# A change to a kernel

A Trainium2 kernel in raw Bass. Each change is traced through the code before it is run; then its result is given, and at the end why.

## The inputs

From the reference program:

~~~python
D_MODEL = 1024
BATCH = 1
SEQ = 1024
DEPTH = 1
DEC_BATCH = 8
DEC_SEQ = 8
PAST_LEN = 1024
PAGE_SIZE = 128
HEAD_DIM = 64
NSA_HEADS = 8
NSA_KV_HEADS = 2
NSA_GROUP = NSA_HEADS // NSA_KV_HEADS
NSA_W = NSA_HEADS * HEAD_DIM
NSA_KV_W = NSA_KV_HEADS * HEAD_DIM
CMP_LEN = 32
CMP_STRIDE = 16
CMP_HID = 128
SLC_BLOCK = 64
SLC_TOPK = 16
WINDOW = 512
RET_HEADS = 4
RET_W = RET_HEADS * HEAD_DIM
RET_CHUNK = 64
MEM_HEADS = 4
MEM_W = MEM_HEADS * HEAD_DIM
N_MEM = 256
MIX_W = NSA_W + RET_W + MEM_W
IN_SIZES = (NSA_W, 2 * NSA_KV_W, 2 * NSA_KV_W, 2 * NSA_KV_W, 3 * NSA_HEADS, NSA_W, RET_W, RET_W, RET_W, RET_W, MEM_W, MEM_W)
IN_W = 2 * NSA_W + 6 * NSA_KV_W + 3 * NSA_HEADS + 4 * RET_W + 2 * MEM_W
Q_BLOCK = 128
ROPE_BASE = 10000.0
EPS = 1e-6
NEG_INF = -1e30
SCALE = HEAD_DIM ** -0.5
kernel_name = 'hymba_nsa_retention_decoder_step'
_drawn_inputs = setup_inputs
def setup_inputs(seed: int = 0) -> dict:
    key = jax.random.key(seed)
    ks = jax.random.split(key, 24)
    f32 = jnp.float32
    nrm = lambda k, s, sc: jax.random.normal(k, s, f32) * sc
    n_pages = PAST_LEN // PAGE_SIZE
    n_used = DEC_BATCH * n_pages
    n_pool = n_used + n_used // 4
    wb = min(WINDOW, PAST_LEN)
    page_table = jax.random.permutation(ks[8], n_pool)[:n_used].reshape(DEC_BATCH, n_pages).astype(jnp.int32)
    return {
        'x_prompt': nrm(ks[0], (BATCH, SEQ, D_MODEL), 1.0),
        'mem_prompt': nrm(ks[1], (BATCH, N_MEM, D_MODEL), 1.0),
        'x_sample': nrm(ks[2], (DEC_BATCH, DEC_SEQ, D_MODEL), 1.0),
        'cache_nsa_cmp': nrm(ks[3], (DEPTH, n_pool, PAGE_SIZE, 2, NSA_KV_HEADS, HEAD_DIM), 1.0),
        'cache_nsa_slc': nrm(ks[4], (DEPTH, n_pool, PAGE_SIZE, 2, NSA_KV_HEADS, HEAD_DIM), 1.0),
        'cache_nsa_win': nrm(ks[5], (DEPTH, DEC_BATCH, wb, 2, NSA_KV_HEADS, HEAD_DIM), 1.0),
        'state_ret': nrm(ks[6], (DEPTH, DEC_BATCH, RET_HEADS, HEAD_DIM, HEAD_DIM), 1.0),
        'cache_mem': nrm(ks[7], (DEPTH, DEC_BATCH, N_MEM, 2, MEM_HEADS, HEAD_DIM), 1.0),
        'page_table': page_table,
        'ln_mix': 1.0 + nrm(ks[9], (DEPTH, D_MODEL), 0.05),
        'w_in': nrm(ks[10], (DEPTH, D_MODEL, IN_W), D_MODEL ** -0.5),
        'cmp_pe': nrm(ks[11], (DEPTH, 2, CMP_LEN, HEAD_DIM), 0.1),
        'cmp_w1': nrm(ks[12], (DEPTH, 2, CMP_LEN * HEAD_DIM, CMP_HID), (CMP_LEN * HEAD_DIM) ** -0.5),
        'cmp_b1': nrm(ks[13], (DEPTH, 2, CMP_HID), 0.02),
        'cmp_w2': nrm(ks[14], (DEPTH, 2, CMP_HID, HEAD_DIM), CMP_HID ** -0.5),
        'ret_gn': 1.0 + nrm(ks[15], (DEPTH, RET_W), 0.05),
        'ln_mem': 1.0 + nrm(ks[16], (DEPTH, D_MODEL), 0.05),
        'w_mem_kv': nrm(ks[17], (DEPTH, D_MODEL, 2 * MEM_W), D_MODEL ** -0.5),
        'w_out': nrm(ks[18], (DEPTH, MIX_W, D_MODEL), MIX_W ** -0.5),
        'ln_final': 1.0 + nrm(ks[19], (D_MODEL,), 0.05),
    }
def setup_inputs(seed=0):
    import zlib
    import numpy as np
    out = dict(_drawn_inputs(seed))
    spreads = {}
    factors = {'cache_nsa_cmp': 2.764,
     'cache_nsa_slc': 4.878,
     'cmp_pe': 5.637,
     'cmp_b1': 8.0,
     'ret_gn': 4.299,
     'cache_mem': 3.24}
    for name, (base, spread) in spreads.items():
        noise = np.random.default_rng([zlib.crc32(name.encode()), seed]).standard_normal(out[name].shape)
        drawn = base * np.exp(spread * noise) if base else spread * noise
        out[name] = jnp.asarray(drawn.astype(out[name].dtype))
    for name, factor in factors.items():
        out[name] = (out[name] * factor).astype(out[name].dtype)
    return out
~~~

## The kernel

This version passes the check below. Parts that the changes do not touch are left out, as marked.

~~~python
import numpy as np
import concourse.bass as bass
from concourse import mybir
F32 = mybir.dt.float32
F32R = mybir.dt.float32r
BF16 = mybir.dt.bfloat16
I32 = mybir.dt.int32
ALU = mybir.AluOpType
ACT = mybir.ActivationFunctionType
AX = mybir.AxisListType
D = 1024
T = 1024
# ... lines 13 to 16 left out
HD = 64
QT = T // 128
NT = QT + 1
# ... lines 20 to 22 left out
KT = D // 128
# ... lines 24 to 27 left out
CHUNKS = [(0, 512, 256), (0, 768, 256), (0, 1816, 256), (0, 2072, 256), (0, 2328, 256), (0, 1024, 280), (1, 0, 256), (0, 1304, 256),
          (1, 256, 256), (0, 256, 256), (0, 2840, 256), (0, 0, 256), (0, 1560, 256), (0, 2584, 256), (0, 3096, 256)]
NCH = len(CHUNKS)
LOG_G = np.log1p(-np.exp2(-5.0 - np.arange(4)))
def tile_rows(n):
    return NS_TOK if n == QT else 128
def tile_col(n):
    return 128 * n if n <= QT else T + NS_TOK + 128 * (n - NT)
def constants():
    f = np.float32
    c = {}
    c["c_ident"] = np.eye(128, dtype=f)
# ... lines 40 to 46 left out
    rb, rs = r // 64, r % 8
    new = []
    for p in range(4):
        j = np.arange(64)
        new.append(np.where((j[None, :] // 8 == 2 * p + rb[:, None]) & (j[None, :] % 8 <= rs[:, None]), 0.0, NEG))
    winh = np.where(np.arange(8)[None, :] <= rs[:, None], NEG, 0.0)
    c["c_mask"] = np.concatenate([causal, tail] + cmpm + new + [winh], axis=1).astype(f)
    half = HD // 2
    inv = (10000.0 ** (-np.arange(half) / half)).astype(f)
# ... lines 56 to 71 left out
    c["c_col"] = np.stack(dec + selkv + selh + selb + [rs], axis=1).astype(f)
    c["c_sum"] = ((r[:, None] // 32 == r[None, :] // 32) & (rs[:, None] == rs[None, :])).astype(f)
# ... lines 74 to 77 left out
M_W = M_WINH + 8
# ... lines 79 to 97 left out
def build(nc, io):
# ... lines 99 to 101 left out
    def S(name):
        if name not in sem:
            sem[name] = nc.alloc_semaphore(name)
        return sem[name]
# ... lines 106 to 108 left out
    mD = nc.dram_tensor("mix_scratch", [T + NS_TOK, D], F32, kind="Internal").ap()
    qD = nc.dram_tensor("q_scratch", [12 * HD, T], F32, kind="Internal").ap()
    pD = nc.dram_tensor("page_scratch", [NDB * NPG, NPG, 2], I32, kind="Internal").ap()
    x_rows = [io["x_prompt"][0, 128 * n:128 * n + 128, :] for n in range(QT)]
    x_rows += [io["x_sample"].rearrange("b s d -> (b s) d")]
    x_rows += [io["mem_prompt"][0, 128 * n:128 * n + 128, :] for n in range(2)]
# ... lines 115 to 123 left out
    ident = fix("ident", [128, 128])
# ... lines 125 to 130 left out
    OC = fix("OC", [128, NT, 256])
    oc_end = fix.at
    small = fix("small", [128, 160])
    gcol = fix("gcol", [128, 2 * KT])
    pt = fix("pt", [1, NDB * NPG], I32)
    rowi = [fix(f"rowi{i}", [128, NDB // 2], I32) for i in range(2)]
    rowf = fix("rowf", [128, NDB // 2])
    arena = fix.at
    WMAX = 280
    HST = 4
    ra = Region(nc, arena, "a_")
    wraw = [ra(f"wraw{i}", [128, 4 * WMAX]) for i in range(2)]
    whi = [ra(f"whi{i}", [128, KT, WMAX], F32R) for i in range(2)]
    wlo = [ra(f"wlo{i}", [128, KT, WMAX], F32R) for i in range(2)]
# ... lines 145 to 151 stand in the diff
    bank = lambda b, n=512: psum[:, 512 * b:512 * b + n]
    CTW = 260
    rc = Region(nc, z_at, "c_")
    w1hi = [None, rc("w1hi1", [128, 2, 8, 128], F32R)]
    w1lo = [None, rc("w1lo1", [128, 2, 8, 128], F32R)]
    cthi = [rc(f"cthi{i}", [128, 2, CTW], F32R) for i in range(2)]
    ctlo = [rc(f"ctlo{i}", [128, 2, CTW], F32R) for i in range(2)]
    assert rc.at >= x_end, (rc.at, x_end)
    w1hi[0] = rc("w1hi0", [128, 2, 8, 128], F32R)
    w1lo[0] = rc("w1lo0", [128, 2, 8, 128], F32R)
    g_at = rc.at
    G = rc("G", [128, 16, 2, 2, HD])
    g_end = rc.at
# ... lines 165 to 176 left out
    xsq = nc.alloc_sbuf_tensor_at("a_xsq", [128, D], F32, offset=g2_at)
# ... lines 178 to 212 left out
    zt = [rp(f"zt{i}", [128, D]) for i in range(2)]
# ... lines 214 to 223 left out
    maskb = rp("maskb", [128, M_W], BF16)
# ... lines 225 to 275 left out
    zs = ru("zs", [NS_TOK, D])
# ... lines 277 to 284 left out
    gf = rd("gf", [128, D])
    assert rd.at <= ident_at, (rd.at, ident_at)
    mt = [nc.alloc_sbuf_tensor_at(f"d_mt{i}", [128, D], F32, offset=at) for i, at in enumerate((qd0_at, qd1_at))]
# ... lines 288 to 290 left out
    xr = [rd(f"xr{i}", [128, D]) for i in range(2)]
    assert rd.at <= split_at + 4 * 12 * 128 * 4
    rd = Region(nc, ks_at, "d_")
    yt = [rd(f"yt{i}", [128, D]) for i in range(2)]
    yo = [rd(f"yo{i}", [128, D]) for i in range(2)]
# ... lines 296 to 322 left out
    ACT_CHUNKS = (5, 7, 12, 13, 14)
    MEM_CHUNKS = (6, 8)
    Q_CHUNKS = (11, 9, 10)
    def turned(j, t):
        return j in Q_CHUNKS and t < QT
    def turned_parts(j, t):
        return 128 * (t // 4), 256 * (t % 4)
    def trunk():
        jobs, steps, late = [], [], []
        def job(j, t):
            jobs.append((j, t))
            late.append(len(jobs) - 1)
            steps.append(("job", len(jobs) - 1))
# ... lines 336 to 352 stand in the diff
                job(0, n - 1)
            evict(2)
            if n == NT - 1:
                steps.append(("gather", 0))
# ... lines 357 to 366 stand in the diff
            sec = [("sec", a - 1)] if u else []
            fetch = [("gather", u + 1)] if u + 1 < NITEM else [("load_rc", 0)]
            groups += [[tr(0)], [tr(1), hid(0), tr(2), hid(1)] + sec, [tr(3), ("regroup", a + 1), hid(2), hid(3), ("gelu", a)], fetch, [tr(4)],
                       [tr(5), hid(4)], [tr(6), hid(5), ("sec", a)], [tr(7), hid(6)] + ([("regroup", a + 2)] if u + 1 < NITEM else []), [hid(7), ("gelu", a + 1)]]
        groups += [[], [("sec", NIDX - 1)], [("rrow", 0), ("r_init", 0), ("rope", 0)], [("rope", 1)], [], [("r_t", 0)], [("r_s", 0)]]
# ... lines 372 to 400 stand in the diff
    def evac_count(q, act):
        return sum(by_act(j) == act for j, _ in proj_jobs[:q + 1])
    def wait_evac(eng, q):
        act = by_act(proj_jobs[q][0])
        eng.wait_ge(S("h_evac_act") if act else S("h_evac_dve"), evac_count(q, act))
    last_job, first_job = {}, {}
    for q, (j, t) in enumerate(proj_jobs):
        last_job[j] = q
        first_job.setdefault(j, q)
    def wait_stored(eng, q):
        for i in range(HST):
            eng.wait_ge(S(f"h_out{i}"), 16 * len(range(i, q + 1, HST)))
    def load_raw(sp, m):
        if m >= 2 * len(ring):
            return
        (kind, j), half = ring[m // 2], m % 2
        if m >= 2:
            sp.wait_ge(S("w_split"), m - 1)
        if kind == "w":
            n = w_n[j]
            sp.dma_start(wraw[half][:, 0:4 * n].rearrange("p (k n) -> p k n", k=4), w_src[j][:, 4 * half:4 * half + 4, :]).then_inc(S(f"w_in{half}"), 16)
        else:
            sp.dma_start(wraw[half][:, 0:1024].rearrange("p (k h) -> p k h", k=8),
                         io["cmp_w1"][0, j].rearrange("(l k q) h -> q l k h", l=2, k=8)[:, half]).then_inc(S(f"w_in{half}"), 16)
    def split_views(e, half):
        kind, j = e
        if kind == "w":
            n, ks = w_n[j], slice(4 * half, 4 * half + 4)
            return wraw[half][:, 0:4 * n].rearrange("p (k n) -> p k n", k=4), whi[j % 2][:, ks, 0:n], wlo[j % 2][:, ks, 0:n]
        return wraw[half][:, 0:1024].rearrange("p (k h) -> p k h", k=8), w1hi[j][:, half], w1lo[j][:, half]
    def split_ops(m):
        return 4 if ring[m // 2][0] == "w" else 1
# ... lines 433 to 440 stand in the diff
                act.wait_ge(S("h_mm"), last_job[e[1] - 2] + 1)
            if half == 0 and e == ("c", 1):
                act.wait_ge(S("x_tr"), 2 * (NT + 2))
            raw, hi, _ = split_views(e, half)
            if e[0] == "w":
                for k in range(4):
# ... lines 447 to 454 stand in the diff
            if e[0] == "w":
                for k in range(4):
                    dve.wait_ge(S("w_hi"), before + k + 1)
                    ins = nc.vector.scalar_tensor_tensor(out=lo[:, k], in0=raw[:, k], scalar=split_gain(e, 4 * half + k), in1=hi[:, k].bitcast(F32), op0=ALU.mult, op1=ALU.subtract)
                ins.then_inc(S("w_split"), 1)
            else:
                dve.wait_ge(S("w_hi"), before + 1)
                nc.vector.tensor_tensor(lo, raw, hi.bitcast(F32), ALU.subtract).then_inc(S("w_split"), 1)
    def mm3_turned(out, j, k, t, first, last):
        c, tok = turned_parts(j, t)
        wh, wl = whi[j % 2][:, k, c:c + 128], wlo[j % 2][:, k, c:c + 128]
        hi, lo = xhi[:, k, tok:tok + 256], xlo[:, k, tok:tok + 256]
        nc.tensor.matmul(out, wh, hi, start=first, stop=False)
# ... lines 468 to 474 left out
            return nc.tensor.matmul(out, both, wl, start=False, stop=last)
        ch, cl = tile_col(t) + (NS_TOK if t > QT else 0), tile_col(t) - (NS_TOK if t > QT else 0)
        hi, lo = xhi[:, k, ch:ch + 128], xlo[:, k, cl:cl + 128]
        nc.tensor.matmul(out, hi, wh, start=first, stop=False)
        nc.tensor.matmul(out, hi, wl, start=False, stop=False)
        return nc.tensor.matmul(out, lo, wh, start=False, stop=last)
    def job_out(q):
        j, t = proj_jobs[q]
        return psum[0:tile_rows(t), 512 * (q % 4):512 * (q % 4) + w_n[j]]
    def x_src(n, g):
        return bank(4 + (2 * n + g) % 4).rearrange("p (k c) -> p k c", k=4)[:, :, 0:tile_rows(n)]
    def x_split(n, g, dst):
        at = tile_col(n) + (NS_TOK if n > QT and dst is xhi or n == QT and dst is xlo else -NS_TOK if n > QT else 0)
# ... lines 488 to 507 stand in the diff
                sp.wait_ge(S("x_ss"), NT + 2)
                sp.dma_start(pe_raw[:], io["cmp_pe"][0].rearrange("v (l q) d -> (v l) (q d)", q=2)).then_inc(S("c_const"), 16)
                for v in range(2):
                    sp.dma_start(b1[:, v:v + 1], io["cmp_b1"][0, v].rearrange("(h o) -> h o", o=1)).then_inc(S("c_const"), 16)
                sp.dma_start(w2[:], io["cmp_w2"][0].rearrange("v h d -> h v d")).then_inc(S("c_const"), 16)
            elif what == "gather" and n == NDB // 2:
                sp.wait_ge(S("c_regroup"), 4 * n)
                wait_stored(sp, last_job[0])
                sp.dma_start(G[0:64].rearrange("c p a k d -> c p (a k d)"),
                             hD[0:T, C_KVC:C_KVC + 256].rearrange("(c p) n -> c p n", p=16)).then_inc(S("g_new"), 16)
            elif what == "load_rc":
                sp.wait_ge(S("c_regroup"), 2 * NIDX)
# ... lines 520 to 537 left out
            elif what == "r_s_out":
# ... lines 539 to 543 left out
            elif what == "load_k":
                sp.wait_ge(S("r_done"), NT)
                sp.wait_ge(S("r_use"), NT)
# ... lines 547 to 556 left out
    def load_r(sp, n):
# ... lines 558 to 560 left out
        r = tile_rows(n)
# ... lines 562 to 572 left out
    def pool_trunk(pool):
# ... lines 574 to 576 left out
        pool.wait_ge(S("x_tr"), 6)
# ... lines 578 to 586 left out
        for what, n in b_steps:
# ... lines 588 to 593 left out
            elif what == "x_end":
                pool.wait_ge(S("x_tr"), 2 * (NT + 2))
                pool.wait_ge(S("x_ss"), NT + 2)
# ... lines 597 to 603 left out
            elif what == "ev":
                j, t = proj_jobs[n]
                r, w = tile_rows(t), w_n[j]
# ... lines 607 to 613 left out
                dst = new_mem[128 * (t - NT):128 * (t - NT) + 128, c:c + w] if j in MEM_CHUNKS else hD[128 * t:128 * t + r, c:c + w]
                pool.dma_start(dst, hst[n % HST][0:r, 0:w]).then_inc(S(f"h_out{n % HST}"), 16)
            elif what == "regroup":
# ... lines 617 to 619 left out
                if n == 0:
                    pool.wait_ge(S("x_ms"), NT + 2)
# ... lines 622 to 632 left out
            elif what == "r_z":
                pool.wait_ge(S("r_rt"), NT)
# ... lines 635 to 639 left out
                pool.wait_ge(S("r_rope"), NT)
# ... lines 641 to 643 left out
    def rope(pool, ch, n):
        r = tile_rows(n)
# ... lines 646 to 659 left out
    def rstd(t):
        return small[0:tile_rows(t), 48 + t:49 + t]
    def pe_trunk(pe):
        def project(q, ks=range(KT)):
# ... lines 664 to 666 left out
            for k in ks:
# ... lines 668 to 671 left out
                elif j in MEM_CHUNKS and q == first_job[j] and k == 0:
                    pe.wait_ge(S("x_lo"), 2 * (NT + 2))
# ... lines 674 to 679 left out
        def regions(c):
# ... lines 681 to 683 left out
            pe.wait_ge(S("c_lo"), c - 1) if c >= 2 else pe.wait_ge(S("x_lo"), 2 * (NT + 2))
            for j in range(4):
                kk, kv = 2 * g + j // 2, j % 2
                l = nc.tensor.transpose(bank(4 + c % 2)[:, 128 * j:128 * j + r], G2[0:r, kv, 2 * kk:2 * kk + 2, :], ident[0:r, 0:r])
            l.then_inc(S("c_tr"), 1)
        def hidden(c):
# ... lines 690 to 698 left out
            out, h, o = bank(6, n), cthi[c % 2], ctlo[c % 2]
# ... lines 700 to 713 left out
            h = hid[idx % 2]
            nb = 2 if u < NDB // 2 else 1
            for kv in range(2):
                if v == 0:
                    i = nc.tensor.matmul(psum[64 * kv:64 * kv + 64, 512 * 7:512 * 7 + 64 * nb], w2[:, 0], h[:, nb * kv:nb * kv + nb], start=True, stop=True)
                else:
                    for b in range(nb):
                        o = 512 * 7 + 128 * b + 64 * kv
                        i = nc.tensor.matmul(psum[0:64, o:o + 64], h[:, nb * kv + b], w2[:, 1], start=True, stop=True)
            i.then_inc(S("c_l2"), 1)
        pe.wait_ge(S("ident_in"), 16)
        pe.wait_ge(S("gain_in"), 32)
        nc.tensor.transpose(bank(7, 2 * KT), graw[:], ident[0:2 * KT, 0:2 * KT]).then_inc(S("gain_tr"), 1)
# ... lines 727 to 733 stand in the diff
                    i = 2 * n + g
# ... lines 735 to 741 stand in the diff
                pe.wait_ge(S("c_lo"), 4 * NIDX)
                for t in range(QT):
                    l = nc.tensor.transpose(bank(4 + t // 4)[:, 128 * (t % 4):128 * (t % 4) + 128], rstd(t).to_broadcast([128, 128]), ident[:])
                    if t % 4 == 3:
                        l.then_inc(S("rrow_tr"), 1)
            elif what == "job":
                project(n)
            elif what == "job_a":
                project(n, range(4))
            elif what == "job_b":
                project(n, range(4, KT))
            elif what == "tr":
                regions(n)
            elif what == "pe":
                pe.wait_ge(S("c_const"), 64)
                pe.wait_ge(S("x_lo"), 2 * (NT + 2))
                nc.tensor.transpose(bank(7, 32), pe_raw[:], ident[0:32, 0:32]).then_inc(S("c_pe"), 1)
# ... lines 759 to 764 left out
            elif what == "r_s":
# ... lines 766 to 768 left out
            elif what == "r_o2":
                pe.wait_ge(S("r_ns"), 1)
                r_states((6, 7)).then_inc(S("r_use"), 1)
            elif what == "ktr":
                pe.wait_ge(S(f"p_k{n // 2}"), 16)
                pe.wait_ge(S("r_done"), NT)
                if n == 4:
                    pe.wait_ge(S("p_klo"), 2)
                    for pr in range(2):
                        for m in range(2):
                            l = nc.tensor.transpose(bank(4)[:, 256 * pr + 128 * m:256 * pr + 128 * m + 128], Kmt[:, m, 128 * pr:128 * pr + 128], ident[:])
                else:
                    for j in range(4):
                        l = nc.tensor.transpose(bank(4 + n)[:, 128 * j:128 * j + 128], Ktok[:, n // 2, 4 * (n % 2) + j, :], ident[:])
                l.then_inc(S("p_ktr"), 1)
    def kv_count(idx):
        return idx + 1 + (idx >= NIDX - 2)
    def ct_views(c, dst):
        r = irows(item(c // 4)[0])
        return (dst[c % 2][:, :, 0:2 * r].rearrange("p k (v c) -> p k v c", v=2),
                bank(4 + c % 2).rearrange("p (k v c) -> p k v c", k=2, v=2)[:, :, :, 0:r])
    def pe_views(c, dst):
        v, g = c // 4, c % 4
        return dst[c % 2][:, :, 256:258], pe_t[:, 16 * v:16 * v + 16].rearrange("p (l k) -> p k l", l=2)[:, 2 * g:2 * g + 2, :]
    def k_views(n, kv):
        if n < 4:
            rows, ks = slice(64 * kv, 64 * kv + 64), slice(512 * (n % 2), 512 * (n % 2) + 512)
            other = slice(64 - 64 * kv, 128 - 64 * kv)
            return KS[rows, n // 2, kv, ks], KS[other, n // 2, kv, ks], psum[rows, 512 * (4 + n):512 * (4 + n) + 512]
# ... lines 798 to 806 stand in the diff
                nc.scalar.copy(x_split(n, g, xhi), x_src(n, g)).then_inc(S("x_hi"), 1)
        act.wait_ge(S("gain_tr"), 1)
        nc.scalar.copy(gcol[:], bank(7, 2 * KT)).then_inc(S("gain_col"), 1)
        act.wait_ge(S("gain_col"), 1)
# ... lines 811 to 820 stand in the diff
                nc.scalar.activation(small[0:r, 32 + n:33 + n], small[0:r, 16 + n:17 + n], ACT.Sqrt).then_inc(S("x_sd"), 1)
            elif what == "hl":
                hi(n)
            elif what == "rrow":
                act.wait_ge(S("c_kv"), kv_count(NIDX - 1))
# ... lines 826 to 833 stand in the diff
                if t == QT:
                    act.wait_ge(S("h_fold"), sum(by_act(k) and u == QT for k, u in proj_jobs[:n + 1]))
                    src = dst[:, 0:w_n[j]]
                else:
                    act.wait_ge(S("h_mm"), n + 1)
                    if n >= HST:
                        act.wait_ge(S(f"h_out{n % HST}"), 16 * (n // HST))
                act.wait_ge(S("x_rs"), NT + 2)
                if j == 5:
                    nc.scalar.activation(dst[:, 0:256], src[:, 0:256], ACT.Copy, scale=rstd(t)).then_inc(S("h_part"), 1)
                    nc.scalar.activation(dst[:, 256:280], src[:, 256:280], ACT.Sigmoid, scale=rstd(t)).then_inc(S("h_evac_act"), 1)
                else:
                    nc.scalar.activation(dst[:, 0:256], src, ACT.Silu, scale=rstd(t)).then_inc(S("h_evac_act"), 1)
# ... lines 847 to 858 left out
            elif what == "gelu":
# ... lines 860 to 867 left out
                nc.scalar.activation(hid[n % 2][:, 0:m, 0:63], bank(6, 64 * m).rearrange("p (g c) -> p g c", c=64)[:, :, 0:63],
                                     ACT.Gelu_apprx_tanh, bias=small[:, 64 + v:65 + v]).then_inc(S("c_gelu"), 1)
# ... lines 870 to 874 left out
            elif what == "r_t":
                r = tile_rows(n)
# ... lines 877 to 881 left out
                nc.scalar.copy(RT[n % 2][:, :, 0:r], bank(4).rearrange("p (i c) -> p i c", i=4)[:, :, 0:r]).then_inc(S("r_rt"), 1)
            elif what == "r_fin":
                act.wait_ge(S("r_ve"), 1)
                nc.scalar.activation(small[:, 116:152], small[:, 80:116], ACT.Sqrt).then_inc(S("r_sd"), 1)
            elif what == "qtr":
                act.wait_ge(S("p_q0"), 32)
                act.wait_ge(S("w_split"), 2 * len(ring))
                nc.scalar.copy(QA[0][:, 4 * n:4 * n + 4, :], qd[0][:, 4 * n:4 * n + 4, :]).then_inc(S("q0_hi"), 1)
            elif what == "ktr":
# ... lines 891 to 894 left out
    def dve_trunk(dve):
# ... lines 896 to 901 left out
        def keep(idx):
            u, v = item(idx)
            dve.wait_ge(S("c_l2"), idx + 1)
            if u < NDB // 2:
                if v == 0:
                    i = nc.vector.tensor_copy(KCs[:, 2 * u:2 * u + 2, :], bank(7, 128))
# ... lines 908 to 917 left out
        for what, n in b_steps:
            if what == "ss":
                r = tile_rows(n)
                dve.wait_ge(S("x_ss"), n + 1)
                nc.vector.tensor_scalar(small[0:r, 16 + n:17 + n], small[0:r, n:n + 1], 1.0 / D, EPS, ALU.mult, ALU.add).then_inc(S("x_ms"), 1)
                if n == 1:
                    dve.wait_ge(S("const_in"), 32)
                    dve.wait_ge(S("ident_in"), 16)
                    nc.vector.tensor_copy(identb[:], ident[:]).then_inc(S("identb"), 1)
            elif what == "rs":
                r = tile_rows(n)
                dve.wait_ge(S("x_sd"), n + 1)
                ch.step(nc.vector.reciprocal(small[0:r, 48 + n:49 + n], small[0:r, 32 + n:33 + n]))
                rsqrt_polish(dve, ch, small[0:r, 48 + n:49 + n], small[0:r, 16 + n:17 + n], small[0:r, 64 + n:65 + n])
# ... lines 932 to 939 stand in the diff
                if n >= HST:
                    dve.wait_ge(S(f"h_out{n % HST}"), 16 * (n // HST))
                dst, at = hst[n % HST][0:NS_TOK, 0:w_n[j]], 512 * (n % 4)
                ch.step(nc.vector.tensor_copy(dst, psum[NS_TOK:2 * NS_TOK, at:at + w_n[j]]))
                if by_act(j):
                    nc.vector.tensor_tensor(dst, dst, job_out(n), ALU.add).then_inc(S("h_fold"), 1)
                else:
                    ch.step(nc.vector.tensor_tensor(dst, dst, job_out(n), ALU.add))
                    nc.vector.tensor_scalar(dst, dst, rstd(QT), None, ALU.mult).then_inc(S("h_evac_dve"), 1)
            elif what == "ev" and not by_act(proj_jobs[n][0]):
                j, t = proj_jobs[n]
                dve.wait_ge(S("h_mm"), n + 1)
                if n >= HST:
                    dve.wait_ge(S(f"h_out{n % HST}"), 16 * (n // HST))
                dst = hst[n % HST][0:tile_rows(t), 0:w_n[j]]
# ... lines 955 to 969 left out
            elif what == "pe":
                dve.wait_ge(S("c_pe"), 1)
                nc.vector.tensor_copy(pe_t[:], bank(7, 32)).then_inc(S("c_pet"), 1)
            elif what == "gelu":
                u, v = item(n)
                if u == 0:
                    dve.wait_ge(S("c_mm"), 4 * n + 4)
                    nc.vector.tensor_tensor(small[:, 64 + v:65 + v], psum[:, 512 * 6 + 256:512 * 6 + 257], b1[:, v:v + 1], ALU.add).then_inc(S("c_bias"), 1)
# ... lines 978 to 982 left out
            elif what == "r_s":
# ... lines 984 to 987 left out
            elif what == "r_o2":
                rv.state(QT, (3,))
            elif what == "r_fin":
                rv.finish()
            elif what == "ktr":
# ... lines 993 to 996 left out
            elif what == "qtr":
                dve.wait_ge(S("q0_hi"), n + 1)
                dve.wait_ge(S("h_mm"), last_job[NCH - 2] + 1)
                nc.vector.tensor_tensor(QB[0][:, 4 * n:4 * n + 4, :], qd[0][:, 4 * n:4 * n + 4, :], QA[0][:, 4 * n:4 * n + 4, :].bitcast(F32), ALU.subtract).then_inc(S("q0_lo"), 1)
            elif what == "maskb":
                dve.wait_ge(S("p_m"), 16)
                nc.vector.tensor_copy(maskb[:], mraw[:]).then_inc(S("p_maskb"), 1)
    KV_BANKS = (5, 6, 4, 5)
    def r_transposes(pe, n):
        r = tile_rows(n)
# ... lines 1007 to 1013 left out
        for i in range(4):
            l = nc.tensor.transpose(bank(4)[:, 128 * i:128 * i + r], ro[n % 2][0:r, 128 * i:128 * i + 128], ident[0:r, 0:r])
        l.then_inc(S("r_tr"), 1)
    def r_scores(pe, n):
        r = tile_rows(n)
# ... lines 1019 to 1026 left out
    def r_output(pe, n):
        r = tile_rows(n)
# ... lines 1029 to 1051 left out
        else:
# ... lines 1053 to 1055 left out
            pe.wait_ge(S("r_at"), 2 * NT)
# ... lines 1057 to 1063 left out
    class retention_dve:
        def __init__(self, dve):
            self.dve, self.ch = dve, Link(dve, S("r_dve"))
        def start(self):
            dve = self.dve
            self.ch.step(nc.vector.memset(small[:, 80:116], 1.0))
# ... lines 1070 to 1072 left out
        def scores(self, n):
            dve = self.dve
            r = tile_rows(n)
# ... lines 1076 to 1084 left out
        def norm(self, n):
            dve, ch = self.dve, self.ch
            r = tile_rows(n)
# ... lines 1088 to 1090 left out
            mu, var = small[0:r, 152:156], small[0:r, 80 + 4 * n:84 + 4 * n]
# ... lines 1092 to 1097 left out
        def state(self, n, banks):
# ... lines 1099 to 1110 left out
            else:
                for g in banks:
                    if g == 3:
                        dve.wait_ge(S("r_use"), NT)
# ... lines 1115 to 1123 left out
        def finish(self):
            dve, ch = self.dve, self.ch
            v, sd, rs = small[:, 80:116], small[:, 116:152], small[:, 116:152]
            nc.vector.tensor_scalar(v, v, 1.0 / HD, EPS, ALU.mult, ALU.add).then_inc(S("r_ve"), 1)
            dve.wait_ge(S("r_sd"), 1)
            ch.step(nc.vector.reciprocal(rs, sd))
            rsqrt_polish(dve, ch, rs, v, small[:, 0:36])
            for n in range(NT):
                r = tile_rows(n)
                oc = OC[0:r, n].rearrange("p (h e) -> p h e", h=4)
                ch.step(nc.vector.tensor_tensor(oc, oc, rs[0:r, 4 * n:4 * n + 4].rearrange("p (h o) -> p h o", o=1).to_broadcast([r, 4, HD]), ALU.mult))
# ... lines 1135 to 1147 left out
    def softmaxes(v):
# ... lines 1149 to 1156 left out
        halves = [(base, n)] if n <= 512 else [(base, n // 2), (base + 512, n // 2)]
        if l % 4 < 2:
            return [(at, 6 * g + j, 0, h, 0, n, halves, 0)]
        return [(at, 6 * g + 2 + j, 1, h, k0, n, halves, 0), (at + 1, 6 * g + 4 + j, 2, h, 0, 64, [(base + 512 + 448, 64)], 640)]
    def tiles_of(v):
        return [(a, k, 128) for a, s in enumerate(softmaxes(v)) for k in range((s[5] + 127) // 128)]
    def sample_groups():
        groups = [[("t", ("sq",))]]
        for g in range(2):
            groups += [[("t", ("mk", b)), ("t", ("mk", b + 1))] for b in range(4 * g, 4 * g + 4, 2)]
            groups += [[("t", ("mq", g))], [("me", g)], [], [("t", ("mt", g))], [], [("t", ("mv", g)), *([("load_pair", 0)] if g == 1 else [])], [("store_mem", g)]]
        for p in range(NPAIR):
            groups += [[("t", ("sc", p))], [("ec", p)], [("nc", p)], [], [("t", ("si", p))]] + ([[]] if p == 0 else [])
            groups += [[("s2", p), ("t", ("kt", p, 4))], [("s3", p), ("t", ("kt", p, 5))]]
            groups += [[("t", ("sw", p))], [("mw", p), ("t", ("kt", p, 0))], [("ew", p), ("t", ("kt", p, 2))], [("t", ("ss", p, 0))],
                       [("t", ("kt", p, 1))], [("t", ("kt", p, 3))], [("t", ("ss", p, 1))], [("ms", p)], [("es", p)], [("t", ("st", p, 2))],
                       [("t", ("st", p, 3))], [("t", ("st", p, 0))], [("t", ("st", p, 1))], [("t", ("sv", p))] + ([("load_pair", p + 1)] if p + 1 < NPAIR else [("load_w", 0), ("load_w", 1)]),
                       [("store_pair", p)]]
        groups += [[("load_fin", 0)], [], [("fin", 0)], [], [], [], []]
        for m in range(4):
            groups += [[("w_hi", 2 * m)], [("w_lo", 2 * m)], [("w_hi", 2 * m + 1)], [("w_lo", 2 * m + 1)] + ([("load_w", m + 2)] if m < 2 else [])]
        return groups
    def schedule():
        chunks, steps, waiting, outs = [], [], [], []
# ... lines 1181 to 1209 left out
        groups = sample_groups()
# ... lines 1211 to 1220 left out
        for v in range(2):
            steps.extend([("qk", v), ("max", v), ("sm", v)])
        for v in range(NV):
            i, l = UNITS[v]
            if v + 2 < NV:
                steps.extend([("qk", v + 2), ("max", v + 2)])
# ... lines 1227 to 1247 left out
            for what, n in groups.pop(0) if v >= first and groups else []:
# ... lines 1249 to 1256 left out
            if v == NV - 8:
                steps.extend([("load_m", 0), ("load_m", 1)])
            if v >= NV - 2:
                d = v - (NV - 2)
                steps.append(("load_x", d))
                for part in range(2):
                    add(("x", d, part))
        assert not groups, len(groups)
        for d in range(NT):
            steps.append(("d", d))
            if d + 2 < NT:
# ... lines 1268 to 1273 left out
            if d + 2 < NT:
# ... lines 1275 to 1277 left out
            if d + 2 < NT:
                steps.append(("load_x", d + 2))
# ... lines 1280 to 1302 left out
    for what, n in p_steps:
# ... lines 1304 to 1321 left out
    def y_half(of, n, jj):
        return of[n % 2][0:tile_rows(D_ORDER[n]), 512 * jj:512 * jj + 512]
    def y_both(n):
        return yo[n % 2][0:tile_rows(D_ORDER[n]), :]
# ... lines 1326 to 1329 left out
    def sp_attend(sp):
# ... lines 1331 to 1354 left out
        for what, n in p_steps:
# ... lines 1356 to 1370 left out
            elif what == "load_w":
# ... lines 1372 to 1376 left out
            elif what == "load_m":
                t = D_ORDER[n]
                if n == 0:
                    sp.wait_ge(S("p_qs"), 3 * (QT - 1))
                    sp.wait_ge(S("s_mxo"), 16)
                    sp.dma_start(gf[:], io["ln_final"].rearrange("(o n) -> o n", o=1).to_broadcast([128, D])).then_inc(S("d_const"), 16)
# ... lines 1383 to 1385 left out
                sp.dma_start(mt[n % 2][0:tile_rows(t)], mD[128 * t:128 * t + tile_rows(t), :]).then_inc(S(f"d_m{n % 2}"), 16)
            elif what == "load_x":
# ... lines 1388 to 1392 left out
                sp.dma_start(xr[n % 2][0:tile_rows(t)], x_rows[t]).then_inc(S(f"d_x{n % 2}"), 16)
            elif what == "y" and n == NT - 1:
                sp.wait_ge(S("d_y"), 2 * n + 1)
                sp.dma_start(y_out(n, 0), y_half(yo, n, 0)).then_inc(S("y_last"), 16)
        for i in range(2):
            sp.wait_ge(S(f"y_out{i}"), 16 * len(range(i, NT - 1, 2)))
# ... lines 1399 to 1405 left out
    def pe_attend(pe):
# ... lines 1407 to 1412 left out
        def qk(v):
# ... lines 1414 to 1425 left out
            for _, _, b, h, k0, n, views, _ in softmaxes(v):
                for a, (at, w) in enumerate(views):
# ... lines 1428 to 1437 left out
                    nc.tensor.matmul(om, identb[:], maskb[:, m_at:m_at + om.shape[1]], start=fresh, stop=False, skip_group_check=True)
# ... lines 1439 to 1448 left out
        def mask_add(out, m_at):
            return nc.tensor.matmul(out, identb[:], maskb[:, m_at:m_at + out.shape[1]], start=False, stop=True, skip_group_check=True)
# ... lines 1451 to 1454 left out
        def transposes(c):
# ... lines 1456 to 1458 left out
            o = bank(4 + c % 3)
            if kind[0] == "p":
# ... lines 1461 to 1465 left out
                for j, (a, k, w) in enumerate(tiles):
                    at = sms[a][7] + 128 * k
                    l = nc.tensor.transpose(o[0:w, 128 * j:128 * j + 128], P[v % 2][:, at:at + w], ident[:])
            elif kind[0] == "o":
                n = kind[1]
                pe.wait_ge(S("p_ot"), n + 1)
                for j in range((numbers(BLOCKS[n][1]).stop - numbers(BLOCKS[n][1]).start) // 2):
                    l = nc.tensor.transpose(o[:, 128 * j:128 * j + 128], OT[:, 128 * j:128 * j + 128], ident[:])
            elif kind[0] == "x":
                _, d, part = kind
                r = tile_rows(D_ORDER[d])
                pe.wait_ge(S(f"d_m{d % 2}"), 16 * (d // 2 + 1))
                for j in range(4):
                    l = nc.tensor.transpose(o[:, 128 * j:128 * j + r], mt[d % 2][0:r, 512 * part + 128 * j:512 * part + 128 * j + 128], ident[0:r, 0:r])
            elif kind[0] == "sq":
                pe.wait_ge(S("s_const"), 96)
                for g in range(4):
                    nc.tensor.transpose(o[:, 64 * g:64 * g + 64], qs[:, g], ident[0:64, 0:64])
                for br in range(2):
                    nc.tensor.transpose(o[:, 256 + 64 * br:320 + 64 * br], kvn[0:NS_TOK, 256 * br:256 * br + 128], ident[0:64, 0:64])
                for pr in range(2):
                    l = nc.tensor.transpose(o[:, 384 + 64 * pr:448 + 64 * pr], qms[:, 128 * pr:128 * pr + 128], ident[0:64, 0:64])
            elif kind[0] == "mk":
                b = kind[1]
                pe.wait_ge(S(f"m_in{b // 4}"), 64)
                for pr in range(2):
                    for m in range(2):
                        l = nc.tensor.transpose(o[:, 256 * pr + 128 * m:256 * pr + 128 * m + 128], MKs[b // 4][:, b % 4, m, 128 * pr:128 * pr + 128], ident[:])
# ... lines 1494 to 1500 left out
            elif kind[0] == "mt":
                g = kind[1]
                pe.wait_ge(S("m_exp"), g + 1)
                for m in range(2):
                    l = nc.tensor.transpose(o[:, 128 * m:128 * m + 128], PM[:, 128 * m:128 * m + 128], ident[:])
# ... lines 1506 to 1511 left out
            elif kind[0] == "kt":
# ... lines 1513 to 1517 left out
                for j in range(4):
                    src = SG[:, k // 2, 4 * (k % 2) + j, 0:128] if k < 4 else WG[:, k - 4, j, 0:128]
                    l = nc.tensor.transpose(o[:, 128 * j:128 * j + 128], src, ident[:])
# ... lines 1521 to 1536 left out
            elif kind[0] == "ss":
# ... lines 1538 to 1540 left out
            elif kind[0] == "st":
                _, p, part = kind
                pe.wait_ge(S("s_exp"), 3 * p + (2 if part == 2 else 3))
                for j, (k, w) in enumerate(S_CHUNKS[part]):
                    l = nc.tensor.transpose(o[0:w, 128 * j:128 * j + 128], s_prob(k, w), ident[:])
# ... lines 1546 to 1608 left out
        for what, n in p_steps:
# ... lines 1610 to 1617 left out
    def pt_copy(eng, copy, c, sem):
# ... lines 1619 to 1627 left out
        copy(PTs[r % NPT][0:w, 0:128 * n], bank(4 + c % 3)[0:w, 0:128 * n]).then_inc(sem, 1)
    def sample_copy(eng, copy, c, sem):
        kind, src = p_chunks[c], bank(4 + c % 3)
# ... lines 1631 to 1649 left out
    def split_src(c):
        r = tile_rows(D_ORDER[p_chunks[c][1]])
        return bank(4 + c % 3).rearrange("p (j c) -> p j c", j=4)[:, :, 0:r]
# ... lines 1653 to 1660 left out
    def act_attend(act):
        nc.scalar.activation(small[:, 152:153], ident[:, 0:1], ACT.Exp).then_inc(S("p_table"), 1)
        act.wait_ge(S("h_mm"), len(proj_jobs))
        def sample_exp(p, j):
            act.wait_ge(S("s_nb"), 3 * p + j + 1)
            dst = (PC[:, 0:63], PW[:], PSl[:])[j]
            nc.scalar.activation(dst, dst, ACT.Exp, bias=snb[:, 4 + j:5 + j], scale=SCALE, accum_out=ssm[:, 4 + j:5 + j]).then_inc(S("s_exp"), 1)
        for what, n in p_steps:
            if what == "sm":
# ... lines 1670 to 1677 left out
                for s in softmaxes(v):
# ... lines 1679 to 1682 left out
                    nc.scalar.activation(dst, s_view(s), ACT.Exp, bias=nb[:, g % NNB:g % NNB + 1],
                                         accum_out=ssum[:, par[i], s[1]:s[1] + 1]).then_inc(S("p_exp"), 1)
# ... lines 1685 to 1698 left out
            elif what == "ot":
# ... lines 1700 to 1703 left out
                nc.scalar.copy(OT[:, 0:64 * (c.stop - c.start)], bank(7, 64 * (c.stop - c.start))).then_inc(S("p_ot"), 1)
# ... lines 1705 to 1711 left out
            elif what == "me":
                act.wait_ge(S("m_nb"), n + 1)
                nc.scalar.activation(PM[:], PM[:], ACT.Exp, bias=snb[:, n:n + 1], scale=SCALE, accum_out=ssm[:, n:n + 1]).then_inc(S("m_exp"), 1)
# ... lines 1715 to 1724 left out
            elif what == "y":
                r = tile_rows(D_ORDER[n])
                for jj in range(2):
# ... lines 1728 to 1730 left out
                    nc.scalar.activation(y_half(yo, n, jj), y_half(yt, n, jj), ACT.Square, accum_out=small[0:r, n + 80 * jj:n + 80 * jj + 1]).then_inc(S("d_ss"), 1)
                act.wait_ge(S("d_ms"), n + 1)
                nc.scalar.activation(small[0:r, 32 + n:33 + n], small[0:r, 16 + n:17 + n], ACT.Sqrt).then_inc(S("d_sd"), 1)
                if n == NT - 1:
                    act.wait_ge(S("d_y"), 2 * n + 2)
                    act.dma_start(y_out(n, 1), y_half(yo, n, 1)).then_inc(S("y_last"), 16)
    def dve_attend(dve):
# ... lines 1738 to 1756 left out
        def normalize(c):
# ... lines 1758 to 1765 left out
            nc.vector.tensor_tensor(Oi[n % 2][:, 0:n_g, :], bank(4 + c % 3, n_g * HD).rearrange("p (u d) -> p u d", d=HD),
# ... lines 1767 to 1771 left out
        def sample_chunk(c):
            kind, o = p_chunks[c], bank(4 + c % 3)
# ... lines 1774 to 1806 left out
            elif kind[0] == "ss":
# ... lines 1808 to 1823 left out
        for what, n in p_steps:
# ... lines 1825 to 1858 left out
            elif what == "ms":
                wait_chunk_read(dve, place["ss", n, 1])
# ... lines 1861 to 1867 left out
            elif what == "y":
                r = tile_rows(D_ORDER[n])
                if n == 0:
                    dve.wait_ge(S("d_const"), 16)
                v, v0 = small[0:r, 16 + n:17 + n], small[0:r, 96 + n:97 + n]
# ... lines 1873 to 1882 left out
                ch.step(nc.vector.tensor_scalar(v0, small[0:r, n:n + 1], 1.0 / D, EPS, ALU.mult, ALU.add))
                dve.wait_ge(S("d_ss"), 2 * n + 2)
                nc.vector.scalar_tensor_tensor(out=v, in0=small[0:r, 80 + n:81 + n], scalar=1.0 / D, in1=v0, op0=ALU.mult, op1=ALU.add).then_inc(S("d_ms"), 1)
                dve.wait_ge(S("d_sd"), n + 1)
                y = small[0:r, 48 + n:49 + n]
                ch.step(nc.vector.reciprocal(y, small[0:r, 32 + n:33 + n]))
                rsqrt_polish(dve, ch, y, v, small[0:r, 64 + n:65 + n])
# ... lines 1890 to 1925 left out
    def pool_attend(pool):
# ... lines 1927 to 1953 left out
        mixed = split = 0
        for what, n in p_steps:
            if what == "q":
                i, part = n
                split = 3 * q_rank[i] + part + 1
# ... lines 1959 to 1966 left out
            elif what == "t" and p_chunks[n][0] == "sq":
# ... lines 1968 to 1971 left out
                if split:
                    pool.wait_ge(S("p_qs"), split)
# ... lines 1974 to 1993 left out
            elif what == "y" and n < NT - 1:
# ... lines 1995 to 2027 left out
_OUTS = [("y_prompt", (1, T, D)), ("y_sample", (NDB, DS, D)),
# ... lines 2029 to 2033 left out
def kernel(**inputs):
# ... lines 2035 to 2037 left out
    arrays, io = {}, {}
    for name, a in {**inputs, **constants()}.items():
        a = np.ascontiguousarray(a)
        arrays[f"in_{name}"] = a
        io[name] = nc.dram_tensor(f"in_{name}", a.shape, mybir.dt.from_np(a.dtype), kind="ExternalInput").ap()
    for name, shape in _OUTS:
        io[name] = nc.dram_tensor(f"out_{name}", shape, F32, kind="ExternalOutput").ap()
# ... lines 2045 to 2047 left out
~~~

## The check

Each version is built for the chip and then run in the instruction-level simulator with its race detector on. The run must end, and the outputs must be finite and agree with the reference within bounds. A version can fail by a data race, a semaphore race, a deadlock, NaN or inf, wrong values, a read of memory that it has not written, or a refusal by the build. The simulator fills memory that was never written with NaN and refuses most reads of bytes that still belong to an earlier tile. The race detector takes semaphore waits and drains, with what follows from them, as order. Queue order serves between TensorE's matmuls and transposes, except in the row-tile case below; on another engine it does not order a compute instruction's write after an earlier compute instruction's read, whatever the distance. It also counts as data races, when nothing orders them, two engines on one PSUM bank and 32-partition quadrant, reads included; two matmuls from different row tiles of one tiling mode into one bank and quadrant; and two Pool instructions in which different Q7 cores both read or both write the same 16 partitions, the cores being counted from each operand's start partition. A wait on an engine's compute instruction covers its earlier compute instructions. Most reads of SBUF or PSUM bytes last written under another tensor's name are refused, padding included.

## Change 1, to the kernel above

~~~diff
--- before.py
+++ after.py
@@ -145,7 +145,8 @@
     hst_at = ra.at
     hst = [ra(f"hst{i}", [128, WMAX]) for i in range(HST)]
     z_at = ra.at
-    xraw = [ra(f"xraw{i}", [128, D]) for i in range(2)]
+    NX = 4
+    xraw = [ra(f"xraw{i}", [128, D]) for i in range(NX)]
     graw = ra("graw", [2 * KT, 128])
     x_end = ra.at
     psum = nc.alloc_psum_tensor("psum", [128, 8 * 512], F32)
@@ -336,17 +337,20 @@
         def evict(behind):
             while len(late) > behind:
                 steps.append(("ev", late.pop(0)))
-        steps.extend([("x", 0), ("split", ("w", 0)), ("hl", 0)])
+        steps.extend([("x", 0), ("split_a", ("w", 0)), ("hl", 0), ("split_b", ("w", 0))])
         jobs.append((0, 0))
         late.append(0)
         steps.extend([("job_a", 0), ("x", 1), ("job_b", 0), ("ss", 0), ("hl", 1), ("ss", 1)])
         for n in range(2, NT + 2):
             steps.append(("x", n))
+            steps.append(("hl", n))
             if n == 2:
-                steps.append(("split", ("w", 1)))
-            steps.extend([("hl", n), ("rs", n - 2), ("ss", n)])
+                steps.extend([("split_a", ("w", 1)), ("split_b", ("w", 1))])
+            if n == NT + 1:
+                steps.extend([("split_a", ("w", 2)), ("split_b", ("w", 2))])
+            steps.extend([("rs", n - 2), ("ss", n)])
             if n == 6:
-                steps.append(("split", ("c", 0)))
+                steps.extend([("split_a", ("c", 0)), ("split_b", ("c", 0))])
             if n >= 3:
                 job(1, n - 3)
             if n <= NT:
@@ -357,10 +361,9 @@
         steps.extend([("rs", NT), ("rs", NT + 1)])
         steps.append(("x_end", 0))
         steps.append(("regroup", 0))
-        steps.append(("split", ("w", 2)))
         evict(0)
         job(1, NT - 1)
-        groups = [[("pe", 0)], [("split", ("c", 1))]]
+        groups = [[("pe", 0)], [("split_a", ("c", 1)), ("split_b", ("c", 1))]]
         for u in range(NITEM):
             a, c = 2 * u, 8 * u
             tr, hid = (lambda k: ("tr", c + k)), (lambda k: ("hid", c + k))
@@ -372,29 +375,29 @@
         for n in range(NT):
             groups.append([("r_t", n + 1)] if n + 1 < NT else [("r_z", 0)])
             groups.append([("r_o", n)] + ([("load_r", n + 2), ("rope", n + 2)] if n + 2 < NT else [("r_bd_out", 0)] if n == QT - 1 else []))
-            groups.append([("r_s", n + 1)] if n + 1 < NT else [("r_o2", 0), ("r_fin", 0), ("r_s_out", 0), ("load_k", 0)])
+            groups.append([("r_s", n + 1)] if n + 1 < NT else [("r_o2", 0)])
             groups.append([])
-        groups += [[], [], [], [], [("ktr", 0), ("ktr", 1)], [("ktr", 2), ("ktr", 3)], [("ktr", 4), ("maskb", 0)], [("qtr", 0), ("qtr", 1)], [("qtr", 2)]]
+        groups += [[("r_fin", 0), ("r_s_out", 0), ("load_k", 0)], [], [], [], [], [("ktr", 0), ("ktr", 1)], [("ktr", 2), ("ktr", 3)], [("ktr", 4), ("maskb", 0)], [("qtr", 0), ("qtr", 1)], [("qtr", 2)]]
         fill = []
         for j in range(2, NCH):
             tiles = (NT, NT + 1) if j in MEM_CHUNKS else range(NT)
             for i, t in enumerate(tiles):
-                if j + 1 < NCH and i == (0 if j in MEM_CHUNKS else 5):
-                    steps.append(("split", ("w", j + 1)))
+                if j + 1 < NCH and i == (0 if j in MEM_CHUNKS else 2 if j + 1 == NCH - 1 else 5):
+                    steps.extend([("split_a", ("w", j + 1)), ("split_b", ("w", j + 1))])
                     fill.append((len(jobs) + 1, ("w", j + 1)))
                 job(j, t)
                 evict(2)
                 if groups:
                     group = groups.pop(0)
                     steps.extend(group)
-                    fill += [(len(jobs) + 1, e) for what, e in group if what == "split"]
+                    fill += [(len(jobs) + 1, e) for what, e in group if what == "split_b"]
                 while fill and fill[0][0] <= len(jobs):
                     steps.append(("load_w", fill.pop(0)[1]))
         evict(0)
         assert not groups, len(groups)
         return jobs, steps
     proj_jobs, b_steps = trunk()
-    ring = [e for what, e in b_steps if what == "split"]
+    ring = [e for what, e in b_steps if what == "split_b"]
     ring_at = {e: 2 * k for k, e in enumerate(ring)}
     def by_act(j):
         return j in ACT_CHUNKS
@@ -433,8 +436,8 @@
     def split_gain(e, k):
         at = (KT if CHUNKS[e[1]][0] else 0) + k
         return gcol[:, at:at + 1]
-    def split_hi(act, e):
-        for half in range(2):
+    def split_hi(act, e, halves):
+        for half in halves:
             m = ring_at[e] + half
             act.wait_ge(S(f"w_in{half}"), 16 * (m // 2 + 1))
             if half == 0 and e[0] == "w" and e[1] >= 2:
@@ -447,8 +450,8 @@
                     nc.scalar.activation(hi[:, k], raw[:, k], ACT.Copy, scale=split_gain(e, 4 * half + k)).then_inc(S("w_hi"), 1)
             else:
                 nc.scalar.copy(hi, raw).then_inc(S("w_hi"), 1)
-    def split_lo(dve, e):
-        for half in range(2):
+    def split_lo(dve, e, halves):
+        for half in halves:
             m = ring_at[e] + half
             before = sum(split_ops(i) for i in range(m))
             raw, hi, lo = split_views(e, half)
@@ -488,20 +491,21 @@
         return (xhi if n == QT else dst)[:, 4 * g:4 * g + 4, at:at + tile_rows(n)]
     def sp_trunk(sp):
         def load_x(n):
-            if n >= 2:
-                sp.wait_ge(S("x_tr"), 2 * (n - 1))
-                sp.wait_ge(S("x_ss"), n - 1)
-            sp.dma_start(xraw[n % 2][0:tile_rows(n), :], x_rows[n]).then_inc(S(f"x_in{n % 2}"), 16)
+            if n >= NX:
+                sp.wait_ge(S("x_tr"), 2 * (n - NX + 1))
+                sp.wait_ge(S("x_ss"), n - NX + 1)
+            sp.dma_start(xraw[n % NX][0:tile_rows(n), :], x_rows[n]).then_inc(S(f"x_in{n % NX}"), 16)
         load_x(0)
         load_raw(sp, 0)
         load_raw(sp, 1)
         load_x(1)
         sp.dma_start(colc[:], io["c_col"]).then_inc(S("const_in"), 16)
         sp.dma_start(pt[:], io["page_table"].rearrange("b p -> (b p)").rearrange("(a n) -> a n", a=1)).then_inc(S("const_in"), 16)
+        load_x(2)
         for what, n in b_steps:
-            if what == "x" and n + 2 < NT + 2:
-                load_x(n + 2)
-            elif what == "split" and n in (("w", 0), ("w", 1), ("c", 0), ("w", 2)) or what == "load_w":
+            if what == "x" and n + 3 < NT + 2:
+                load_x(n + 3)
+            elif what == "split_b" and n in (("w", 0), ("w", 1), ("c", 0), ("w", 2)) or what == "load_w":
                 load_raw(sp, ring_at[n] + 2)
                 load_raw(sp, ring_at[n] + 3)
             elif what == "x_end":
@@ -727,7 +731,7 @@
         for what, n in b_steps:
             if what == "x":
                 r = tile_rows(n)
-                pe.wait_ge(S(f"x_in{n % 2}"), 16 * (n // 2 + 1))
+                pe.wait_ge(S(f"x_in{n % NX}"), 16 * (n // NX + 1))
                 if n == 1:
                     pe.wait_ge(S("gain_col"), 1)
                 for g in range(2):
@@ -735,7 +739,7 @@
                     if i >= 4:
                         pe.wait_ge(S("x_lo"), i - 3)
                     for k in range(4):
-                        l = nc.tensor.transpose(bank(4 + i % 4)[:, 128 * k:128 * k + r], xraw[n % 2][0:r, 128 * (4 * g + k):128 * (4 * g + k) + 128], ident[0:r, 0:r])
+                        l = nc.tensor.transpose(bank(4 + i % 4)[:, 128 * k:128 * k + r], xraw[n % NX][0:r, 128 * (4 * g + k):128 * (4 * g + k) + 128], ident[0:r, 0:r])
                     l.then_inc(S("x_tr"), 1)
             elif what == "rrow":
                 pe.wait_ge(S("x_rs"), QT)
@@ -798,9 +802,9 @@
         rows, other = slice(64 * kv, 64 * kv + 64), slice(64 - 64 * kv, 128 - 64 * kv)
         return KM[rows, kv::2, :], KM[other, kv::2, :], psum[rows, 2048:2560].rearrange("p (h m) -> p h m", h=2)
     def act_trunk(act):
+        act.dma_start(ident[:], io["c_ident"]).then_inc(S("ident_in"), 16)
         act.dma_start(graw[0:KT], io["ln_mix"].rearrange("o (k p) -> (o k) p", p=128)).then_inc(S("gain_in"), 16)
         act.dma_start(graw[KT:2 * KT], io["ln_mem"].rearrange("o (k p) -> (o k) p", p=128)).then_inc(S("gain_in"), 16)
-        act.dma_start(ident[:], io["c_ident"]).then_inc(S("ident_in"), 16)
         def hi(n):
             for g in range(2):
                 act.wait_ge(S("x_tr"), 2 * n + g + 1)
@@ -811,10 +815,10 @@
         for what, n in b_steps:
             if what == "ss":
                 r = tile_rows(n)
-                act.wait_ge(S(f"x_in{n % 2}"), 16 * (n // 2 + 1))
+                act.wait_ge(S(f"x_in{n % NX}"), 16 * (n // NX + 1))
                 if n >= 1:
                     act.wait_ge(S("x_ss"), n)
-                nc.scalar.activation(xsq[0:r, :], xraw[n % 2][0:r, :], ACT.Square, accum_out=small[0:r, n:n + 1]).then_inc(S("x_ss"), 1)
+                nc.scalar.activation(xsq[0:r, :], xraw[n % NX][0:r, :], ACT.Square, accum_out=small[0:r, n:n + 1]).then_inc(S("x_ss"), 1)
             elif what == "rs":
                 r = tile_rows(n)
                 act.wait_ge(S("x_ms"), n + 1)
@@ -826,8 +830,8 @@
                 for g in range(2):
                     act.wait_ge(S("rrow_tr"), g + 1)
                     nc.scalar.activation(rrow[:, 512 * g:512 * g + 512], bank(4 + g), ACT.Copy, scale=SCALE).then_inc(S("rrow"), 1)
-            elif what == "split":
-                split_hi(act, n)
+            elif what in ("split_a", "split_b"):
+                split_hi(act, n, (int(what == "split_b"),))
             elif what == "ev" and by_act(proj_jobs[n][0]):
                 j, t = proj_jobs[n]
                 src, dst = job_out(n), hst[n % HST][0:tile_rows(t)]
@@ -932,8 +936,8 @@
                 nc.vector.tensor_copy(small[0:r, 64 + n:65 + n], small[0:r, 48 + n:49 + n]).then_inc(S("x_rs"), 1)
             elif what == "hl":
                 lo(n)
-            elif what == "split":
-                split_lo(dve, n)
+            elif what in ("split_a", "split_b"):
+                split_lo(dve, n, (int(what == "split_b"),))
             elif what == "ev" and proj_jobs[n][1] == QT:
                 j = proj_jobs[n][0]
                 dve.wait_ge(S("h_mm"), n + 1)
~~~

### Trace

**Step 1. Inventory, in the diff's order.**
- `NX = 4`: `xraw` goes from two to four [128, 1024] buffers; `graw` and `x_end` move up 8192 bytes.
- `trunk()` head: `split` becomes `split_a`, `split_b`, with `hl 0` between the halves of w0. `hl n` moves ahead of the w1 split, and w2 moves into n = NT+1 = 10.
- After the loop: the old w2 split is dropped and c1 is halved.
- Tail groups: `r_fin`, `r_s_out`, `load_k` go two groups later, and one group is added.
- Split of the last chunk: i = 2 instead of 5. `fill` and `ring` filter on `split_b`.
- `split_hi`, `split_lo` take `halves`.
- `load_x`: modulus NX, prefetch distance 3, semaphores `x_in0..3`.
- PE: `x_in`, `xraw` modulus. ACT: `ident` DMA first, `ss` modulus, split dispatch. DVE: split dispatch.

**Step 2. Does the larger `xraw` overlap something live?** Offsets from `z_at`: `xraw` 0 to 16384, `graw` 16384 to 16896. In `rc`, w1hi1 is 0 to 8192, w1lo1 8192 to 16384, cthi0 16384 to 18464, and ctlo1 ends at 24704. `assert rc.at >= x_end` compares 24704 with 16896 and holds. w1hi0, used from n = 6 while x tiles are live, starts at 24704. G starts at 41088. In `rc`, only w1hi1, w1lo1 and cthi0 overlay the x buffers.

**Step 3. Are those overlays ordered?** w1hi1 is written by ACT at split c1, after `act.wait_ge(S("x_tr"), 2 * (NT + 2))`, which covers all PE reads. ACT's own Square reads need completion too. `rs 10` waits `x_ms` 11, DVE raises that only after `x_ss` 11, and the step precedes c1. w1lo1 now lies on xraw2 and xraw3, which is new. DVE writes it after `dve.wait_ge(S("w_hi"), before + 1)`, an increment ACT makes behind those same waits, so the order carries over. cthi0 lies on `graw`, whose sole reader is the gain transpose. ACT waits `gain_tr` 1 before its loop and w1 data must pass through ACT before any region step, so that reader is finished.

**Step 4. The x ring.** The first loads, 0, 1, 2 and then 3 (at x 0), take fresh buffers. At x 1, `load_x(4)` waits `x_tr` 2 and `x_ss` 1: both transposes and the Square of tile 0. At x 4, `load_x(7)` waits 8 and 4, which is tile 3, in xraw3. At x 7, `load_x(10)` waits 14 and 7, which is tile 6, in xraw2. x 8 would be tile 11, excluded by `n + 3 < NT + 2`. Reads of tile 10 wait `x_in2` for 16 * 3, and tiles 2, 6, 10 give 48. Could a second DMA on `x_in0` meet the first wait? Tile 4 is issued only after PE and ACT have both passed their tile 0 waits, since `x_tr` and `x_ss` follow those. One transfer per semaphore is in flight, as the Trainium skill's DMA page demands.

**Step 5. Can SP block in a cycle?** SP order: x 0 load 3; split_b w0, raw 2 and 3 wait `w_split` 1 and 2; x 1 load 4; x 2 load 5; split_b w1, raw 4 and 5 wait 3 and 4. `w_split` 2 needs w0 half 1 and `hl 0`, hence only x 0 and raw 0, 1, all issued. `load_x(4)` needs `ss 0`, whose input is present. The w1 split comes after `hl 2` on ACT. That needs tile 2 (preloaded), `x_lo` 1 and 2 for its banks, and job_b 0, which needs w0. Nothing there needs a later SP step. At c0 (n = 6), raw 6 and 7 wait 5 and 6, while tiles 7, 8 and 9 were issued by x 6. No cycle closes.

**Step 6. Order of halves.** `ring` from `split_b` reads w0, w1, c0, w2, c1, w3 and onward, as before. m stays monotone on ACT and DVE because every a is followed by its own b with no other split between. Load m waits `w_split` m-1, exactly the completion of m-2 in the same `wraw` half. `before` depends on m only. For w0 the inserted `hl 0` touches `x_hi` and `x_lo`, not `w_hi`. PE's unprinted waits in `project` see the same `w_split` counts, 1 after half 0 and 2 after half 1.

**Step 7. w2 at n = 10.** It rewrites whi0 and wlo0. ACT waits `h_mm` for `last_job[0]`, which is job(0, 8), placed at n = 9 by `job(0, n - 1)`. On PE that job precedes x 10, and `hl 10` on ACT already needs x 10. So the wait can be met and the old readers are done. DVE's lo half goes through `w_hi`. Its raw data, 6 and 7, were requested at c0. SP then requests raw 8 and 9 for c1 after `w_split` 7 and 8, before `x_end`; nothing in the w2 split needs `x_end`. Next, `rs 8` on ACT needs `x_ms` 9 from `ss 8`, earlier on DVE. It closes.

**Step 8. PSUM banks at the start.** x 0 uses banks 4, 5; x 1 uses 6, 7 and waits `gain_col` 1 before bank 7 is overwritten. Jobs use banks 0 to 3. Moving the `ident` DMA only reorders transfers with separate `ident_in` and `gain_in` semaphores, and PE waits both in full.

**Step 9. Last chunk's split at i = 2.** For j = 13, w14 is placed after job(13, 1). It waits `last_job[12]`, two jobs back, whose bank needs an eviction four jobs earlier, already placed by `evict(2)`. whi0 is read by chunk 12 and next by 14, while chunk 13 uses whi1. Raw w14 comes with `load_w` of w13 in chunk 12. Its own `load_w` returns at `m >= 2 * len(ring)`.

**Step 10. Group count.** Job slots: 11 * 9 + 2 * 2 = 103. With five items, the groups are 2 + 40 + 7 + 36 + 10 = 95, so `assert not groups` holds. `r_o2` is slot 84 and `r_fin` slot 86. `qtr 0, 1` is slot 94, with job(13, 8) before it, and `qtr 2` is slot 95, beside job(14, 0). DVE's wait on `last_job[NCH - 2]` is met by slot 94's own job. ACT's `w_split` 2 * len(ring) is met by w14, split before slot 88.

**Step 11. Does delaying `r_fin` expose shared columns?** `finish` writes small 80:152 and scratch 0:36. `rstd` lives in 48:57, outside both, so evictions in between are safe. x statistics ended long before. `load_k` still waits `r_done` and `r_use`, and its consumers wait on their own `p_` semaphores. In `finish`, ACT's Sqrt waits `r_ve`, and DVE waits `r_sd`. The body of `load_k` and the placement of `qd` are left out; only its issue time moved, later.

**Step 12. Weighing.** No fault was found. The riskiest new access is DVE's w1lo1 write over xraw2 and xraw3. It is closed by ACT's `x_tr` wait and `rs 10`'s `x_ms` wait, carried through `w_hi`. Residual risk sits in left-out lines, such as those around the pool's `x_tr` 6 wait and those of `load_k`. The forecast is that the version passes.

Verdict before the run: it passes the check (chance of passing: 88 in 100).

### Result

The version passed the check. It also gave the right result on a Trainium2 chip.

## Why change 1 passed

A near version deadlocked:

~~~text
DeadlockException: Deadlock detected!
simulate(): machine quiescent with 29 timeline(s) still parked — deadlock:
  core 0 I-11735: parked on SemWait { wait: SyncWait { sync_type: semaphore, id: 211, ant_name: Some("w_hi"), wait_mode: sem_ge_imm, wait_value: Some(1), wait_reg: None }, receive_overhead_ns: 7 }
  core 0 I-1435: parked on SemWait { wait: SyncWait { sync_type: semaphore, id: 106, ant_name: Some("w_split"), wait_mode: sem_ge_imm, wait_value: Some(1), wait_reg: None }, receive_overhead_ns: 12 }
[cut]
~~~

From that version to this one:

~~~diff
--- before.py
+++ after.py
@@ -504,6 +504,6 @@
         load_x(2)
         for what, n in b_steps:
-            if what == "x" and 1 <= n and n + 2 < NT + 2:
-                load_x(n + 2)
+            if what == "x" and n + 3 < NT + 2:
+                load_x(n + 3)
             elif what == "split_b" and n in (("w", 0), ("w", 1), ("c", 0), ("w", 2)) or what == "load_w":
                 load_raw(sp, ring_at[n] + 2)
@@ -832,5 +832,5 @@
                     nc.scalar.activation(rrow[:, 512 * g:512 * g + 512], bank(4 + g), ACT.Copy, scale=SCALE).then_inc(S("rrow"), 1)
             elif what in ("split_a", "split_b"):
-                split_hi(act, n, (what == "split_b",))
+                split_hi(act, n, (int(what == "split_b"),))
             elif what == "ev" and by_act(proj_jobs[n][0]):
                 j, t = proj_jobs[n]
@@ -938,5 +938,5 @@
                 lo(n)
             elif what in ("split_a", "split_b"):
-                split_lo(dve, n, (what == "split_b",))
+                split_lo(dve, n, (int(what == "split_b"),))
             elif what == "ev" and proj_jobs[n][1] == QT:
                 j = proj_jobs[n][0]
~~~

The split edit could most easily have broken where `halves` reaches `act.wait_ge(S(f"w_in{half}"), 16 * (m // 2 + 1))`. `S(name)` allocates a semaphore for any new string, so the value's type decides the name. `(int(what == "split_b"),)` gives 0 or 1, hence `w_in0` and `w_in1`, the names that `load_raw` increments.

The near version passed `(what == "split_b",)`. `False` and `True` add and slice like 0 and 1, but they format as `w_inFalse` and `w_inTrue`, which no DMA increments. ACT would stop in the first `split_a`, before any `w_hi` increment. That fits the message: one timeline parked on `w_hi` 1, as in `split_lo`'s `before + k + 1` at k = 0, and one on `w_split` 1, which `load_raw(sp, 2)` and PE's `project` ask for. ACT's own wait is likely among the lines cut. The rule comes from the code: `S` and the f-string.

The x ring holds as well: `load_x` waits `2 * (n - NX + 1)` transposes and `n - NX + 1` squares before reusing a buffer. The later overlay of `w1lo1` on `xraw2` and `xraw3` is ordered by ACT's `x_tr` 22 and the `rs` wait on `x_ms` 11, carried to DVE by `w_hi`.

The trace in hindsight. The forecast was right. Steps 3 to 7 decided it: overlays, ring and split order hold on recount.

No step examined how `halves` turns into a semaphore name; step 6 checked only m and `before`, so the place where the near version broke went unseen.

Step 11 is false in "`rstd` lives in 48:57": `rstd(t)` runs to t = 10, so the columns are 48:59, still clear of 0:36 and 80:152.

Step 10 miscounts the groups: each item adds nine, `fetch` included, so the five items give 45 and the total is 2 + 45 + 7 + 36 + 10 = 100. `r_o2` is slot 89, `r_fin` slot 91, and the two `qtr` groups are slots 99 and 100, beside job(14, 4) and job(14, 5). The assert still holds, as 100 is within 103, and job(13, 8) and the w14 split still come before both `qtr` groups.

Steps 6 and 11 lean on left-out lines of `project` and `load_k`. The pass settles, for the simulator, the doubts about those and the pool's `x_tr` 6 wait; the chip run gave the right result separately.

To carry over. When a change passes a half index that is also formatted into a semaphore name, check its type and the exact string on both the waiting and the incrementing side: a boolean slices correctly but names another semaphore.
